# A change to a kernel

A Trainium2 kernel in raw Bass. Each change is traced through the code before it is run; then its result is given, and at the end why.

## The inputs

From the reference program:

~~~python
D_MODEL = 1024
BATCH = 1
SEQ = 256
DEPTH = 2
N_MIXERS = 2
N_GLA_LAYERS = (DEPTH + 1) // 2
N_DIFF_LAYERS = DEPTH // 2
RMS_EPS = 1e-6
GLA_HEADS = 4
GLA_DK = D_MODEL // 2 // GLA_HEADS
GLA_DV = D_MODEL // GLA_HEADS
GLA_GATE_RANK = 16
GLA_TAU = 16.0
GLA_CHUNK = 64
GLA_QK = GLA_HEADS * GLA_DK
GLA_V = GLA_HEADS * GLA_DV
GLA_IN = 2 * GLA_QK + 2 * GLA_V + GLA_GATE_RANK
DIFF_HEADS = D_MODEL // 128
DIFF_DH = 64
DIFF_DV = 2 * DIFF_DH
DIFF_QK = 2 * DIFF_HEADS * DIFF_DH
DIFF_VW = DIFF_HEADS * DIFF_DV
DIFF_IN = 2 * DIFF_QK + DIFF_VW
ROPE_DIMS = DIFF_DH // 4
ROPE_THETA = 500000.0
Q_BLOCK = 128
PEER_HEADS = 8
PEER_NKEYS = 128
PEER_N_EXPERTS = PEER_NKEYS * PEER_NKEYS
PEER_DKEY = 128
PEER_TOPK = 16
PEER_TOKEN_BLOCK = 128
kernel_name = "hybrid_gla_diffattn_peer"
_drawn_inputs = setup_inputs
def setup_inputs(seed: int = 0) -> dict:
    key = jax.random.key(seed)
    ks = jax.random.split(key, 24)
    f32 = jnp.float32
    D = D_MODEL
    def nrm(k, shape, scale):
        return jax.random.normal(k, shape, f32) * scale
    x = jax.random.normal(ks[0], (BATCH, SEQ, D), f32)
    positions = jnp.broadcast_to(jnp.arange(SEQ, dtype=jnp.int32)[None, :], (BATCH, SEQ))
    return {
        "x": x,
        "positions": positions,
        "norm_mix": 1.0 + nrm(ks[1], (DEPTH, D), 0.02),
        "norm_ffn": 1.0 + nrm(ks[2], (DEPTH, D), 0.02),
        "norm_final": 1.0 + nrm(ks[3], (D,), 0.02),
        "gla_w_in": nrm(ks[4], (N_GLA_LAYERS, D, GLA_IN), D ** -0.5),
        "gla_w_gate_up": nrm(ks[5], (N_GLA_LAYERS, GLA_GATE_RANK, GLA_QK), GLA_GATE_RANK ** -0.5),
        "gla_b_gate": nrm(ks[6], (N_GLA_LAYERS, GLA_QK), 0.1),
        "gla_norm": 1.0 + nrm(ks[7], (N_GLA_LAYERS, GLA_HEADS, GLA_DV), 0.02),
        "gla_w_out": nrm(ks[8], (N_GLA_LAYERS, GLA_V, D), GLA_V ** -0.5),
        "diff_w_in": nrm(ks[9], (N_DIFF_LAYERS, D, DIFF_IN), D ** -0.5),
        "diff_lambda_q1": nrm(ks[10], (N_DIFF_LAYERS, DIFF_DH), 0.1),
        "diff_lambda_k1": nrm(ks[11], (N_DIFF_LAYERS, DIFF_DH), 0.1),
        "diff_lambda_q2": nrm(ks[12], (N_DIFF_LAYERS, DIFF_DH), 0.1),
        "diff_lambda_k2": nrm(ks[13], (N_DIFF_LAYERS, DIFF_DH), 0.1),
        "diff_norm": 1.0 + nrm(ks[14], (N_DIFF_LAYERS, DIFF_HEADS, DIFF_DV), 0.02),
        "diff_w_out": nrm(ks[15], (N_DIFF_LAYERS, DIFF_VW, D), DIFF_VW ** -0.5),
        "peer_w_query": nrm(ks[16], (DEPTH, D, PEER_HEADS * 2 * PEER_DKEY), D ** -0.5),
        "peer_sub_keys": nrm(ks[17], (DEPTH, PEER_HEADS, 2, PEER_NKEYS, PEER_DKEY), PEER_DKEY ** -0.5),
        "peer_u": nrm(ks[18], (DEPTH, PEER_N_EXPERTS, D), D ** -0.5),
        "peer_v": nrm(ks[19], (DEPTH, PEER_N_EXPERTS, D), PEER_HEADS ** -0.5),
    }
def setup_inputs(seed=0):
    import zlib
    import numpy as np
    out = dict(_drawn_inputs(seed))
    spreads = {}
    factors = {'norm_final': 3.006, 'diff_lambda_q1': 6.422, 'diff_norm': 3.406}
    for name, (base, spread) in spreads.items():
        noise = np.random.default_rng([zlib.crc32(name.encode()), seed]).standard_normal(out[name].shape)
        drawn = base * np.exp(spread * noise) if base else spread * noise
        out[name] = __import__('jax').numpy.asarray(drawn.astype(out[name].dtype))
    for name, factor in factors.items():
        out[name] = (out[name] * factor).astype(out[name].dtype)
    return out
~~~

## The kernel

This version passes the check below. Parts that the changes do not touch are left out, as marked.

~~~python
import math
from contextlib import ExitStack
import numpy as np
import concourse.bass as bass
from concourse import mybir
P = 128
D = 1024
KD = D // P
SEQ = 256
NT = SEQ // P
EPS = 1e-6
NEG = -3.0e38
BANK = 512
GH, GDK, GDV, GCH, GRANK, GTAU = 4, 128, 256, 64, 16, 16.0
NCH = SEQ // GCH
DH, DDH, DDV = 8, 64, 128
ROPE, THETA = 16, 500000.0
PH, NK, TOPK = 8, 128, 16
HP = 2 * PH
SLOTS = PH * TOPK
PICKS = NT * SLOTS
NEXP = NK * NK
DIAGS = 8
LIST = 2 * TOPK
LISTS = SLOTS // LIST
TILES = 2 * NT
ROWS = TILES * SLOTS
FILL_NS = 1000
START = (0, 128, 256, 384)
BASE = (134, 262)
FINAL = 434
LANDED = 4
AHEAD = 7
TICKS = ROWS + LANDED + 4
IN_T, IN_STEP, TURN = 5, 0.65, 1.5
HEAD = 3
IN_END = [IN_T + KD * IN_STEP * (b + 1) + (TURN if b > 3 else 0) for b in range(6)]
ATT_T = IN_END[5] + TURN
NORM_O = ATT_T + (DH + 1) * HEAD + 1
OUT_T = NORM_O + 3
OUT_END = [OUT_T + 1 + KD * IN_STEP * (b + 1) for b in range(2)]
FFN_T = OUT_END[1] + 1
Q_T, Q_STEP = FFN_T + 4.5, 0.3
Q_END = [Q_T + 4 * KD * Q_STEP * (b + 1) for b in range(4)]
SEARCH_T, PAIR_T = Q_END[0] + 3, 16
SEARCH = [0, 17, 34, 52, 66, 84, 100, 112] + [t + SEARCH_T + PAIR_T * b for t in BASE for b in range(LISTS)]
SEARCH[10], SEARCH[11] = BASE[1] + 2, BASE[1] + IN_END[1] + 2
GATE_LAG, SETTLE_FIRST = 4, 5
FIVE_T = 11
ADD_T, HN2_T = (8, 13), 15
QUERY_T, QUERY_TICKS = {1: 11, 2: 20, 3: 28, 4: 42, 5: 57, 6: 74, 7: 90}, 14
TURN2_T = 24
UNITS = (("q", 0), ("q", 1), ("k", 0), ("k", 1), ("v", 0), ("v", 1), ("r", 0), ("r", 1), ("v", 2), ("out", 0),
         ("out", 1), ("v", 3), ("query", 0), ("scores", 0), ("r", 2), ("r", 3), ("out", 2), ("out", 3), ("query", 1), ("scores", 1), ("query", 2),
         ("query", 3), ("scores", 2), ("query", 4), ("scores", 3), ("query", 5), ("scores", 4),
         ("query", 6), ("scores", 5), ("query", 7), ("scores", 6), ("scores", 7))
def query_ticks(n):
# ... lines 58 to 73 stand in the diff
A_AT, A_ST, A_KN = (2560, 0), (3072, 512, 1536), 4096
A_QRY, A_SC = 2560, (3072, 3584, 0, 512)
A_HN, A_CAND, A_EQ = 26624, 28672, 29184
A_TS, A_TI, A_TIF, A_BS, A_BP, A_PAF, A_IJ, A_SM, A_GG = 24576, 24832, 25088, 25344, 25472, 25600, 25856, 26112, 26128
A_PA = A_TI
A_HALF = (0, 2048, 16384, 18432)
A_GAIN, A_DV, A_KT, A_KEYT1, A_FINAL = 22528, 26624, 28672, 30720, 30720
ROW = 2 * D
FIRST = ("spare", "raw0", "raw1", 6144, 4096)
EARLY = ("work0", "work1", "spare", "raw0", "raw1", 6144, 4096, "work2", "work3")
LATE = (8192, 10240, 12288, 14336, 20480, "spare", "raw0", "raw1", 6144, 4096)
def homes():
    home, turn, before, last, used = [], [], [], {}, {}
    for n in range(ROWS):
        if n < len(FIRST):
            at = FIRST[n]
        elif n < SLOTS:
            at = EARLY[(n - len(FIRST)) % len(EARLY)]
        else:
            at = LATE[(n - SLOTS) % len(LATE)]
        home.append(at)
        turn.append(used.get(at, 0))
        before.append(last.get(at, -1))
        used[at], last[at] = used.get(at, 0) + 1, n
    return home, turn, before
HOME, TURNS, BEFORE = homes()
ADDED = [n for n in range(16, 80, 6)]
SUMMED = [n for n in range(ROWS) if n not in ADDED]
def summed_to(n):
    return sum(k <= n for k in SUMMED)
def added_to(n):
    return sum(k <= n for k in ADDED)
def trunk_kernel(nc, x, x_t, gains_t, positions, norm_ffn, norm_final,
                 gla_in, gla_low, gla_w_gate_up, gla_out,
                 diff_in, lq1, lk1, lq2, lk2, diff_out,
                 peer_query, peer_keys_t, peer_uv, out):
    f32, f32r, bf16 = mybir.dt.float32, mybir.dt.float32r, mybir.dt.bfloat16
    i32, u32 = mybir.dt.int32, mybir.dt.uint32
    ALU, ACT, AX = mybir.AluOpType, mybir.ActivationFunctionType, mybir.AxisListType
    ctx = ExitStack()
    with ctx:
        def sb(name, shape, dt=f32):
            return ctx.enter_context(nc.sbuf_tensor(name, shape, dt))
        sems = {}
        def S(name):
            if name not in sems:
                sems[name] = ctx.enter_context(nc.semaphore(name))
            return sems[name]
        arena = sb("arena", [P, 32768])
        h = sb("h", [P, NT, D])
        hnT = sb("hnT", [P, NT, KD, P])
        raw = sb("raw", [P, 4, D])
        ident = sb("ident", [P, P])
        iota = sb("iota", [P, TOPK])
        causalT = sb("causalT", [P, P])
        causal_add = sb("causal_add", [P, P])
        hrows = sb("hrows", [P, NT, D])
        gains = sb("gains", [P, 36])
        stat = sb("stat", [P, 64])
        gate_up = hrows[0:GRANK, 1, 0:GH * GDK]
        gate_low = hrows[0:GRANK, 1, GH * GDK:GH * GDK + SEQ]
        pos_i = sb("pos_i", [P, NT], i32)
        w_glr = sb("w_glr", [P, KD, GRANK])
        g_e3 = sb("g_e3", [P, D])
        work = sb("work", [P, 8 * D])
        rt = sb("rt", [P, 576])
        spare = sb("spare", [P, ROW])
        bank_all = ctx.enter_context(nc.psum_tensor("banks", [P, 8 * BANK], f32))
        def bank(b, n=1):
            return bank_all[:, b * BANK:(b + n) * BANK]
        def ar(off, n):
            return arena[:, off:off + n]
        def unit_bank(kind, n):
            return 4 + (UNITS.index((kind, n)) + 1) % 4
        G_MIX, G_GLA, G_DIFF, G_BG = 0, 16, 24, 32
        ST_SS, ST_V, ST_Y, ST_T, ST_DEC = 0, 8, 16, 24, 32
        words = hnT[:].rearrange("p m k t -> p (m k t)")
        dots, acts, weights, places = (words[:, k * PICKS:(k + 1) * PICKS] for k in range(4))
        diags = g_e3
        def x1(unit, off=0, n=D):
# ... lines 154 to 178 left out
        def _(sp):
# ... lines 180 to 199 left out
            def load_halves(m, first, w, blocks):
                for j in range(2 * blocks):
                    n = 24 * m + first + j
# ... lines 203 to 223 left out
        def _(pool):
            pool.memset(ident[:], 0.0).then_inc(S("const0"), 1)
            pool.wait_ge(S("const0"), 1)
            pool.affine_select(out=ident[:], in_=ident[:], compare_op=ALU.not_equal, fill=1.0,
# ... lines 228 to 250 left out
            for n in range(ROWS):
# ... lines 252 to 255 left out
                elif n % LIST == 0:
                    pool.wait_ge(S("listed"), n // LIST + 1)
# ... lines 258 to 265 left out
                if BEFORE[n] in ADDED:
                    pool.wait_ge(S("v_added"), added_to(BEFORE[n]))
                elif BEFORE[n] >= 0:
                    pool.wait_ge(S("v_used"), summed_to(BEFORE[n]))
                o = n % PICKS
# ... lines 271 to 275 left out
        def _(pe):
# ... lines 277 to 337 left out
            def gla_scores():
                pe.wait_ge(S("klT_ready"), 1)
                for m in range(NT):
                    for hh in range(GH):
                        last = nc.tensor.transpose(bank(2 + m)[:, hh * P:(hh + 1) * P],
                                                   g_e4[:, hh * SEQ + m * P:hh * SEQ + (m + 1) * P], ident[:])
# ... lines 344 to 365 left out
            def gla_out(m):
# ... lines 367 to 382 left out
                last.then_inc(S("gla_o_done"), 1)
            def o_transposes(m):
                if m == 0:
                    pe.wait_ge(S("aT_ready"), NT)
                for k in range(KD):
# ... lines 388 to 390 left out
                    last = nc.tensor.transpose(bank_all[:, c:c + P], ar(A_R + m * D + k * P, P), ident[:])
                    if k % 4 == 3:
                        last.then_inc(S("o_transposed"), 1)
            def hn2_transposes(m):
                for k in range(KD):
                    if k % 4 == 0:
                        pe.wait_ge(S("hn2_ready"), 2 * m + k // 4 + 1)
                    last = nc.tensor.transpose(bank_all[:, 2 * BANK + k * P:2 * BANK + (k + 1) * P],
                                               hrows[:, m, k * P:(k + 1) * P], ident[:])
# ... lines 400 to 424 left out
            def expert_sum(n):
# ... lines 426 to 430 left out
                pe.wait_ge(S("diag_ready"), summed_to(n))
                wait_landed(pe, n)
                slot = (summed_to(n) - 1) % DIAGS
                for half in range(2):
                    last = nc.tensor.matmul(bank(2 * (tile % NT) + half),
                                            diags[:, slot * P:(slot + 1) * P],
                                            v_row(n)[:, half * 512:(half + 1) * 512],
                                            start=(n % SLOTS == 0), stop=(n % SLOTS == SLOTS - 1))
                    if n == ROWS - 1 and half == 0:
                        last.then_inc(S("half_summed"), 1)
                last.then_inc(S("v_used"), 1)
            summed = 0
            def at(t):
                nonlocal summed
                while summed < ROWS and SUM_T[summed] < int(t):
                    if summed not in ADDED:
                        expert_sum(summed)
                    summed += 1
# ... lines 449 to 461 left out
            def turn(src, b, done):
                for k in range(KD):
                    last = nc.tensor.transpose(bank_all[:, b * BANK + k * P:b * BANK + (k + 1) * P],
                                               src[:, k * P:(k + 1) * P], ident[:])
                last.then_inc(S(done), 1)
            def diff(m, t):
# ... lines 468 to 479 left out
                def attn_transposes(n):
# ... lines 481 to 483 left out
                    for kt in range(m + 1):
                        last = nc.tensor.transpose(bank(2 * m + n % 2)[:, kt * P:(kt + 1) * P],
                                                   x1(X_ATT, n % 2 * 256 + kt * P, P), ident[:])
# ... lines 487 to 496 left out
                first = m * DH
                for k in range(DH + 2):
                    at(t + HEAD * k)
                    if k < DH:
                        scores(first + k)
                    if k >= 2:
                        outputs(first + k - 2)
                    at(t + HEAD * k + 1)
                    if 1 <= k <= DH:
                        attn_transposes(first + k - 1)
            def layer1(m):
                t = BASE[m]
# ... lines 509 to 512 left out
                turn(x1(X_HX), 4, "mix_turned")
                at(t + IN_T)
                pe.wait_ge(S("mix_T"), m + 1)
                for b in range(6):
                    if b == 4:
                        at(t + IN_END[3])
                        pe.wait_ge(S("rope_ready"), 2 * m + 1)
                        turn(x1(X_Q), 6, "q_turned")
# ... lines 521 to 526 left out
                turn(x1(X_K), 6, "k_turned")
                at(t + ATT_T)
                pe.wait_ge(S("in1_evicted"), 6 * m + 6)
                pe.wait_ge(S("k_T"), m + 1)
                diff(m, t + ATT_T)
                at(t + OUT_T)
                pe.wait_ge(S("o1_rows"), m + 1)
                turn(x1(X_O), 6, "o1_turned")
# ... lines 535 to 540 left out
                turn(hrows[:, m, :], 6, "ffn1_turned")
                at(t + Q_T)
                pe.wait_ge(S("ffn1_T"), m + 1)
                for b in range(4):
                    query1(m, b, t + Q_END[b] - 4 * KD * Q_STEP)
                at(t + Q_END[3] + 1)
# ... lines 547 to 632 left out
        def _(act):
            A = nc.scalar.activation
# ... lines 635 to 639 left out
            def root(n, width):
                act.wait_ge(S("mean_ready"), n)
                A(stat[:, ST_T:ST_T + width], stat[:, ST_V:ST_V + width], ACT.Sqrt).then_inc(S("root_ready"), 1)
            def hx_rows():
                act.preload_act_table(ACT.Sqrt)
                act.wait_ge(S("x0_loaded"), 16)
                A(raw[:, 0, :], h[:, 0, :], ACT.Square, accum_out=stat[:, ST_SS:ST_SS + 1]
# ... lines 647 to 649 left out
            def gate_low_out():
                act.wait_ge(S("gate_inner_done"), 1)
                A(gate_low, bank(4)[0:GRANK, 0:SEQ], ACT.Copy).then_inc(S("gate_low_ready"), 1)
            def unit_out(kind, n, dst, function=ACT.Copy, scale=1.0):
                act.wait_ge(S(f"{kind}_done"), n + 1)
                A(dst, bank(unit_bank(kind, n)), function, scale=scale).then_inc(S(f"{kind}_out"), 1)
            def q_out(n):
                unit_out("q", n, ar(A_Q + n * 512, 512), scale=GDK ** -0.5)
            def k_out(n):
                unit_out("k", n, ar(A_K + n * 512, 512))
            def v_out(n):
                unit_out("v", n, ar(A_V + n * 512, 512))
            def r_out(n):
                unit_out("r", n, ar(A_R + n * 512, 512), ACT.Silu)
            def query_out(n):
                act.wait_ge(S("scores_done"), n)
                unit_out("query", n, ar(A_QRY, 512))
            def scores_out(n):
                if n >= 4:
                    act.wait_ge(S("listed"), n - 3)
                unit_out("scores", n, scores_of(n % 4))
            def first_query_out(half):
                act.wait_ge(S(("query0_half_done", "query_done")[half]), 1)
                A(ar(A_QRY + half * 256, 256), bank(unit_bank("query", 0))[:, half * 256:(half + 1) * 256], ACT.Copy
                  ).then_inc(S(("query0_half_out", "query_out")[half]), 1)
            def first_scores_out(half):
                if half == 0:
                    act.wait_ge(S("states_ready"), 2)
                act.wait_ge(S(("scores0_half_done", "scores_done")[half]), 1)
                A(scores_of(0)[:, half * 256:(half + 1) * 256],
                  bank(unit_bank("scores", 0))[:, half * 256:(half + 1) * 256], ACT.Copy
                  ).then_inc(S(("scores0_half_out", "scores_out")[half]), 1)
            def gla_abs():
                act.wait_ge(S("z_ready"), 1)
                A(g_t, g_z, ACT.Abs).then_inc(S("act_chain"), 1)
            def gla_exp():
                act.wait_ge(S("act_chain"), 1)
                A(g_t, g_t, ACT.Exp, scale=-1.0).then_inc(S("act_chain"), 1)
            def gla_ln():
                act.wait_ge(S("act_chain"), 2)
                A(g_t, g_t, ACT.Ln, bias=1.0).then_inc(S("ln_ready"), 1)
            def gla_exps():
                act.wait_ge(S("x1_ready"), 1)
                A(g_e1, g_x, ACT.Exp, scale=1 / GTAU).then_inc(S("exps_ready"), 1)
                act.wait_ge(S("exps_ready"), 1)
                A(g_e2, g_x, ACT.Exp, scale=-1 / GTAU).then_inc(S("exps_ready"), 1)
                A(g_e3[:], g_cum, ACT.Exp, scale=1 / GTAU).then_inc(S("exps_ready"), 1)
                last_cum = g_cum.rearrange("p (g c) -> p g c", c=GCH)[:, :, GCH - 1]
                A(stat[:, ST_DEC:ST_DEC + GH * NCH], last_cum, ACT.Exp, scale=1 / GTAU).then_inc(S("exps_ready"), 1)
                act.wait_ge(S("x2_ready"), 1)
                A(g_e4, g_t, ACT.Exp, scale=1 / GTAU).then_inc(S("exps_ready"), 1)
            def gla_keys():
                act.wait_ge(S("kn_transposed"), 1)
                A(ar(A_KN, 1024), bank(2, 2), ACT.Copy).then_inc(S("kn_ready"), 1)
            def squared(m):
                return ar(A_HN + D, D) if m else raw[:, 0, :]
            def o_squares(m):
                act.wait_ge(S("gla_o_done"), m + 1)
                for hh in range(GH):
                    last = A(squared(m)[:, hh * GDV:(hh + 1) * GDV],
                             bank_all[:, 2 * BANK + hh * GDV:2 * BANK + (hh + 1) * GDV], ACT.Square,
                             accum_out=stat[:, ST_SS + hh:ST_SS + hh + 1])
                last.then_inc(S("o_squares"), 1)
            def o_root(m):
                act.preload_act_table(ACT.Sqrt)
                root(2 + 2 * m, GH)
            def o_turned(m, ks):
                for k in ks:
                    act.wait_ge(S("o_transposed"), 2 * m + k // 4 + 1)
                    c = 2 * m * BANK + k * P
                    A(hnT[:, m, k, :], bank_all[:, c:c + P], ACT.Copy,
                      scale=gains[:, G_GLA + k:G_GLA + k + 1]).then_inc(S(("oT_low", "oT_high")[k // 4]), 1)
            def squares2(m):
                act.wait_ge(S("out_out"), 2 * m + 2)
                A(squared(m), h[:, m, :], ACT.Square, accum_out=stat[:, ST_SS:ST_SS + 1]
                  ).then_inc(S("squares_summed"), 1)
                root(3 + 2 * m, 1)
            def hn2_turned(m, half):
                act.wait_ge(S("hn2_transposed"), 2 * m + half + 1)
                A(ar(A_HN + m * D + half * 512, 512), bank(2 + half), ACT.Copy).then_inc(S("hn2T_ready"), 1)
            def sincos():
                act.wait_ge(S("angles_ready"), 1)
                A(rt[:, 0:64], rt[:, 0:64], ACT.Sin).then_inc(S("sincos_ready"), 1)
            def lam_exps():
                act.wait_ge(S("lam_dots"), 1)
                A(stat[:, 50:52], stat[:, 48:50], ACT.Exp).then_inc(S("lam_exps"), 1)
            def gate_exps(n):
                act.wait_ge(S("gate_args"), n + 1)
                gg = ar(A_GG + n * LIST % PICKS, LIST)
# ... lines 739 to 774 stand in the diff
                A(dst, src, ACT.Copy, scale=scale).then_inc(S(done), 1)
            def gained1(turned, m, b, gain, done):
                act.wait_ge(S(turned), m + 1)
                for k in range(KD):
                    last = A(x1(X_T, k * P, P), bank_all[:, b * BANK + k * P:b * BANK + (k + 1) * P], ACT.Copy,
                             scale=gains[:, gain + k:gain + k + 1])
                last.then_inc(S(done), 1)
            def squares1(n, m):
                A(x1(X_HX), h[:, m, :], ACT.Square, accum_out=stat[:, ST_SS:ST_SS + 1]
                  ).then_inc(S("squares_summed"), 1)
                root(n, 1)
            def exps(n, m):
                w = (m + 1) * P
                act.wait_ge(S("max_ready"), n + 1)
                if n >= 2:
                    act.wait_ge(S("attn_ready"), n - 1)
                for half in range(2):
                    last = A(x1(X_P, n % 2 * 512 + half * 256, w), x1(X_S, n % 2 * 512 + half * 256, w), ACT.Exp,
                             bias=stat[:, 52 + (n % 2) * 2 + half:53 + (n % 2) * 2 + half],
                             accum_out=stat[:, 56 + (n % 2) * 2 + half:57 + (n % 2) * 2 + half])
                last.then_inc(S("exp_ready"), 1)
            def diff(m, t):
                w, first = (m + 1) * P, m * DH
                for k in range(DH + 1):
                    at(t + HEAD * k + 2)
                    if k < DH:
                        exps(first + k, m)
                    if k > 0:
                        n = first + k - 1
                        act.wait_ge(S("attn_transposed"), n + 1)
                        if k > 2:
                            act.wait_ge(S("diff_o_done"), n - 1)
                        evicted(x1(X_ATT, 512 + n % 2 * 256, w), bank(2 * m + n % 2)[:, 0:w], "attnT_ready")
                at(t + HEAD * (DH + 1) + 1)
                act.wait_ge(S("diff_o_done"), first + DH)
                for hh in range(DH):
                    last = A(x1(X_SQ, hh * DDV, DDV), bank_all[:, 4 * BANK + hh * DDV:4 * BANK + (hh + 1) * DDV],
                             ACT.Square, accum_out=stat[:, ST_SS + hh:ST_SS + hh + 1])
                last.then_inc(S("o1_squares"), 1)
                root(7 + 3 * m, DH)
            def layer1(m):
                t = BASE[m]
                at(t)
                act.wait_ge(S("h_updated"), 2 * (m + 1))
                squares1(6 + 3 * m, m)
                at(t + 3)
                gained1("mix_turned", m, 4, G_MIX + KD, "mix_T")
                for b in range(6):
                    at(t + IN_END[b])
                    act.wait_ge(S("half_used"), 24 * m + 2 * (b + 1))
                    evicted(x1((X_Q, X_K)[b // 2], b % 2 * 512, 512) if b < 4 else ar(A_DV + m * D + b % 2 * 512, 512),
                            bank((6, 7, 4, 5, 4, 5)[b]), "in1_evicted", DDH ** -0.5 if b < 2 else 1.0)
                    if b == 4:
                        act.wait_ge(S("q_turned"), m + 1)
                        evicted(x1(X_QT), bank(6, 2), "q_T")
                act.wait_ge(S("k_turned"), m + 1)
                A(ar(A_KT, DH * SEQ).rearrange("p (h k) -> p h k", k=SEQ)[:, :, m * P:(m + 1) * P],
                  bank(6, 2).rearrange("p (h k) -> p h k", k=P), ACT.Copy).then_inc(S("k_T"), 1)
                diff(m, t + ATT_T)
                at(t + OUT_T)
                gained1("o1_turned", m, 6, G_DIFF, "o1_T")
                at(t + FFN_T)
                act.wait_ge(S("out1_added"), 2 * (m + 1))
                squares1(8 + 3 * m, m)
                at(t + FFN_T + 3)
                act.wait_ge(S("ffn1_turned"), m + 1)
                evicted(x1(X_T), bank(6, 2), "ffn1_T")
                for b in range(4):
                    at(t + Q_END[b])
                    act.wait_ge(S("half_used"), 24 * m + 16 + 2 * (b + 1))
                    evicted(x1(X_QRY, b * 512, 512), bank(4 + b), "qry1_evicted")
                    at(t + Q_END[b] + 2)
                    act.wait_ge(S("scores1_done"), 4 * m + b + 1)
                    evicted(x1(X_SC, b * 512, 512), bank(4 + b), "sc1_evicted")
            def rows_copied():
                act.wait_ge(S("ffn1_rows"), NT)
                act.wait_ge(S("sc1_evicted"), 4 * NT)
                A(bank(6, 2), hrows[:, NT - 1, :], ACT.Copy).then_inc(S("rows_copied"), 1)
            hx_rows()
            gate_low_out()
            sincos()
            gla_abs()
            gla_exp()
            lam_exps()
            q_out(0)
            gla_ln()
            q_out(1)
            gla_exps()
            k_out(0)
            k_out(1)
            v_out(0)
            gla_keys()
            v_out(1)
            act.preload_act_table(ACT.Silu)
            o_squares(0)
            r_out(0)
            o_root(0)
            act.preload_act_table(ACT.Silu)
            r_out(1)
            act.preload_act_table(ACT.Sqrt)
            o_turned(0, range(KD // 2))
            v_out(2)
            squares2(0)
            hn2_turned(0, 0)
            first_query_out(0)
            first_scores_out(0)
            first_query_out(1)
            first_scores_out(1)
            v_out(3)
            act.preload_act_table(ACT.Silu)
            r_out(2)
            at(1)
            o_squares(1)
            o_root(1)
            act.preload_act_table(ACT.Silu)
            r_out(3)
            o_turned(1, range(KD // 2))
            at(ADD_T[1] + 1)
            squares2(1)
            at(QUERY_T[1] + query_ticks(1))
            query_out(1)
            scores_out(1)
            at(QUERY_T[2] + query_ticks(2))
            query_out(2)
            at(TURN2_T + 1)
            hn2_turned(1, 0)
            hn2_turned(1, 1)
            for n in range(3, 4 * NT):
                at(QUERY_T[n] + 4)
                scores_out(n - 1)
                at(QUERY_T[n] + query_ticks(n))
                query_out(n)
            at(QUERY_T[7] + QUERY_TICKS + 2)
            scores_out(4 * NT - 1)
            for m in range(NT):
                layer1(m)
            rows_copied()
            at(FINAL)
            act.wait_ge(S("h_updated"), 6)
            squares1(12, 0)
            act.preload_act_table(ACT.Gelu)
            at(TICKS)
            act.preload_act_table(ACT.Sqrt)
            act.wait_ge(S("h_updated"), 7)
            A(x1(X_HX, 0, 512), h[:, 1, 0:512], ACT.Square, accum_out=stat[:, ST_SS:ST_SS + 1]
              ).then_inc(S("squares_summed"), 1)
            root(13, 1)
            act.wait_ge(S("out_ready"), 3)
            act.dma_start(out[0, P:2 * P, 512:1024], ar(A_FINAL + D + 512, 512)).then_inc(S("last_stored"), 16)
        @block.vector
        def _(dve):
            V = nc.vector
            chain = 0
            def link(ins):
                nonlocal chain
# ... lines 930 to 944 left out
            def hx_rows():
                link(V.memset(ar(A_HX + NT * P, P), 1.0))
                dve.wait_ge(S("x1_loaded"), 16)
                link(V.tensor_tensor_reduce(out=raw[:, 1, :], in0=h[:, 1, :], in1=h[:, 1, :], scale=1.0,
# ... lines 949 to 953 left out
                for m in range(NT):
                    V.tensor_scalar(ar(A_HX + m * P, P), ident[:], stat[:, ST_Y + m:ST_Y + m + 1], None, ALU.mult
# ... lines 956 to 1078 left out
            def lam_dots():
                dve.wait_ge(S("lam_loaded"), 64)
                for s in range(2):
                    link(V.tensor_tensor_reduce(out=rt[:, 512:576], in0=rt[:, 256 + 128 * s:320 + 128 * s],
                                                in1=rt[:, 320 + 128 * s:384 + 128 * s], scale=1.0, scalar=0.0,
# ... lines 1084 to 1101 left out
            def diff(m, t):
                w, first = (m + 1) * P, m * DH
# ... lines 1104 to 1118 left out
                def combined(n):
                    bf = n % 2
                    dve.wait_ge(S("exp_ready"), n + 1)
                    if n > first:
# ... lines 1123 to 1132 left out
                for k in range(DH + 1):
                    at(t + HEAD * k)
                    if k > 0:
                        combined(first + k - 1)
                    at(t + HEAD * k + 1)
                    if k < DH:
                        mask_and_max(first + k)
# ... lines 1140 to 1147 left out
            def mix_rows(m):
                t = BASE[m]
# ... lines 1150 to 1156 left out
            def turned(m, s):
                at(BASE[m] + IN_END[2 * s + 1] + 1)
                dve.wait_ge(S("in1_evicted"), 6 * m + 2 * s + 2)
                rope((X_Q, X_K)[s], m)
            def attended(m):
                t = BASE[m]
                diff(m, t + ATT_T)
# ... lines 1164 to 1182 left out
            def dot(n):
                wait_landed(dve, n)
                o = n % PICKS
                normed = hrows[:, o // SLOTS, :]
                if n >= ROWS - SLOTS:
                    dve.wait_ge(S("rows_copied"), 1)
                    normed = bank(6, 2)
                V.tensor_tensor_reduce(out=u_row(n), in0=u_row(n), in1=normed, scale=1.0,
                                       scalar=0.0, op0=ALU.mult, op1=ALU.add, accum_out=dots[:, o:o + 1]
                                       ).then_inc(S("u_dotted"), 1)
            def added(n):
                if added_to(n) > 1:
                    dve.wait_ge(S("v_added"), added_to(n) - 1)
                dve.wait_ge(S("weighted"), n + 1)
                o = n % PICKS
                V.scalar_tensor_tensor(out=h[:, 0, :], in0=v_row(n), scalar=weights[:, o:o + 1], in1=h[:, 0, :],
                                       op0=ALU.mult, op1=ALU.add).then_inc(S("v_added"), 1)
            ticks = settled = 0
            def at(t):
                nonlocal ticks, settled
                while ticks < int(t):
                    if 0 <= ticks - LANDED < ROWS:
                        dot(ticks - LANDED)
                    if ticks == ADD_T[0]:
                        add_out(1, 0)
                    if ticks == ADD_T[1]:
                        add_out(1, 1)
                    if ticks == HN2_T:
                        hn2_rows(1)
                    for n in ADDED:
                        if SUM_T[n] == ticks:
                            added(n)
                    while settled < TILES * LISTS and max(needed_at(settled) + GATE_LAG, SETTLE_FIRST) <= ticks:
                        settle(settled)
                        settled += 1
                    ticks += 1
            def tops(off, half, b):
                return ar(off + b * 4 * TOPK, 4 * TOPK).rearrange("p (h q k) -> p h q k", h=2, q=2)[:, :, half, :]
            def search(tile, b):
                t = SEARCH[tile * LISTS + b]
                at(t)
                first = tile % NT * SLOTS + b * LIST
                spent = 0
                latest = START[tile] + b * LIST - AHEAD
# ... lines 1227 to 1260 left out
                bs, bp, gg = A_BS + b * LIST, A_BP + b * LIST, A_GG + first
# ... lines 1262 to 1264 left out
                b3 = ar(bs, LIST).rearrange("p (g k) -> p g k", k=TOPK)
                g3 = ar(gg, LIST).rearrange("p (g k) -> p g k", k=TOPK)
                V.tensor_tensor(g3, b3, b3[:, :, 0:1].broadcast_to([P, 2, TOPK]), ALU.subtract
                                ).then_inc(S("gate_args"), 1)
                pa, paf, ij = A_PA + b * 4 * TOPK, A_PAF + b * 2 * LIST, A_IJ + b * 2 * LIST
                pu = ar(bp, LIST).bitcast(u32)
                V.tensor_scalar(ar(pa, LIST).bitcast(u32), pu, 4, None, ALU.logical_shift_right)
                step(V.tensor_scalar(ar(pa + LIST, LIST).bitcast(u32), pu, 15, None, ALU.bitwise_and))
                used(600)
                ordered()
                step(V.tensor_copy(ar(paf, 2 * LIST), ar(pa, 2 * LIST).bitcast(u32)))
                e3 = e.rearrange("p (s k) -> p s k", k=TOPK)
                e4 = e.rearrange("p (h s k) -> p h s k", h=2, s=TOPK)
                for half in range(2):
                    ordered()
                    step(V.tensor_tensor(e3, ar(paf + half * LIST, LIST).unsqueeze(2).broadcast_to([P, LIST, TOPK]),
                                         iota[:].unsqueeze(1).broadcast_to([P, LIST, TOPK]), ALU.is_equal))
# ... lines 1282 to 1287 left out
                    step(V.tensor_reduce(ar(ij + half * LIST, LIST), e3, AX.X, ALU.add))
                    used(600)
                ordered()
                step(V.tensor_scalar(ar(ij, LIST), ar(ij, LIST), float(NK), float(tile // NT * NEXP), ALU.mult, ALU.add))
                ordered()
                V.tensor_tensor(places[:, first:first + LIST].bitcast(i32), ar(ij, LIST), ar(ij + LIST, LIST),
                                ALU.add).then_inc(S("listed"), 1)
            def first_search(j):
# ... lines 1296 to 1320 left out
                last = V.tensor_tensor(ar(A_GG + c, TOPK), ar(bs, TOPK), ar(bs, 1).broadcast_to([P, TOPK]), ALU.subtract)
# ... lines 1322 to 1343 left out
            def settle(n):
                g3 = ar(A_GG + n * LIST % PICKS, LIST).rearrange("p (g k) -> p g k", k=TOPK)
# ... lines 1346 to 1351 left out
                V.tensor_tensor(g3, g3, ar(sm + 2, 2).unsqueeze(2).broadcast_to([P, 2, TOPK]), ALU.mult
                                ).then_inc(S("settled"), 1)
            def add_experts(tile):
                m = tile % NT
                dve.wait_ge(S("v_used"), summed_to((tile + 1) * SLOTS - 1))
                if tile == 0 and ADDED:
                    dve.wait_ge(S("v_added"), len(ADDED))
# ... lines 1359 to 1368 left out
            def final_rows():
                dve.wait_ge(S("half_summed"), 1)
                V.tensor_tensor(h[:, 1, 0:512], h[:, 1, 0:512], bank(2), ALU.add).then_inc(S("h_updated"), 1)
                dve.wait_ge(S("v_used"), summed_to(ROWS - 1))
                V.tensor_tensor(h[:, 1, 512:1024], h[:, 1, 512:1024], bank(3), ALU.add).then_inc(S("h_updated"), 1)
                dve.wait_ge(S("h_updated"), 8)
                link(V.tensor_tensor_reduce(out=x1(X_T, 0, 512), in0=h[:, 1, 512:1024], in1=h[:, 1, 512:1024], scale=1.0,
# ... lines 1376 to 1409 left out
            at(LANDED + 1)
# ... lines 1411 to 1442 left out
def kernel(**inputs):
# ... lines 1444 to 1463 left out
    for name in _INS:
        a = _np.ascontiguousarray(inputs[name])
        arrays[f"in_{name}_dram"] = a
        args.append(nc.dram_tensor(f"in_{name}_dram", a.shape, _mybir.dt.from_np(a.dtype), kind="ExternalInput").ap())
    for i, (shape, dtype) in enumerate(_OUTS):
        dt = _mybir.dt.from_np(_np.dtype(dtype))
        args.append(nc.dram_tensor(f"out_{i}_dram", shape, dt, kind="ExternalOutput").ap())
# ... lines 1471 to 1473 left out
~~~

## The check

Each version is built for the chip and then run in the instruction-level simulator with its race detector on. The run must end, and the outputs must be finite and agree with the reference within bounds. A version can fail by a data race, a semaphore race, a deadlock, NaN or inf, wrong values, a read of memory that it has not written, or a refusal by the build. The simulator fills memory that was never written with NaN and refuses most reads of bytes that still belong to an earlier tile.

## Change 1, to the kernel above

~~~diff
--- before.py
+++ after.py
@@ -58,16 +58,8 @@
     return 4 if n <= 2 else QUERY_TICKS
 def needed_at(n):
     return START[n // LISTS] + n % LISTS * LIST
-def groups():
-    out, n = [], 0
-    while n < ROWS:
-        narrow = all(not b + ATT_T - 2 <= n + LANDED < b + NORM_O + 2 for b in BASE)
-        size = 1 if n >= ROWS - 2 else 2 if narrow or n % 4 else 4
-        out.append((n, size))
-        n += size
-    return out
-GROUPS = groups()
-SUM_T = [first + size + LANDED + j for first, size in GROUPS for j in range(size)]
+SUM_LAG = 2
+SUM_T = [n + LANDED + SUM_LAG for n in range(ROWS)]
 WBLK = KD * 512
 A_Q, A_K, A_V, A_R, A_HX, A_KEYT = 24576, 25600, 26624, 28672, 28672, 30720
 A_WQ = 8192
@@ -739,36 +731,30 @@
                 A(gg, gg, ACT.Exp).then_inc(S("gate_exps"), 1)
                 act.preload_act_table(ACT.Gelu)
             ticks = acted = raised = 0
-            def expert_weights(g):
-                first, size = GROUPS[g]
-                o = first % PICKS
-                act.wait_ge(S("u_dotted"), first + size)
-                A(acts[:, o:o + size], dots[:, o:o + size], ACT.Gelu).then_inc(S("gelu_done"), 1)
-                act.wait_ge(S("settled"), first // LIST + 1)
-                act.wait_ge(S("gelu_done"), g + 1)
-                for n in range(first, first + size):
-                    o = n % PICKS
-                    A(weights[:, o:o + 1], acts[:, o:o + 1], ACT.Copy, scale=ar(A_GG + o, 1)
-                      ).then_inc(S("weighted"), 1)
-                for n in range(first, first + size):
-                    if n in ADDED:
-                        continue
-                    o, turn = n % PICKS, summed_to(n) - 1
-                    if n == 0:
-                        act.wait_ge(S("gla_o_done"), NT)
-                    if turn >= DIAGS:
-                        act.wait_ge(S("v_used"), turn - DIAGS + 1)
-                    act.wait_ge(S("weighted"), n + 1)
-                    A(diags[:, turn % DIAGS * P:(turn % DIAGS + 1) * P], ident[:], ACT.Copy, scale=weights[:, o:o + 1]
-                      ).then_inc(S("diag_ready"), 1)
+            def expert_weight(n):
+                o, turn = n % PICKS, summed_to(n) - 1
+                act.wait_ge(S("u_dotted"), n + 1)
+                A(acts[:, o:o + 1], dots[:, o:o + 1], ACT.Gelu).then_inc(S("gelu_done"), 1)
+                act.wait_ge(S("settled"), n // LIST + 1)
+                act.wait_ge(S("gelu_done"), n + 1)
+                A(weights[:, o:o + 1], acts[:, o:o + 1], ACT.Copy, scale=ar(A_GG + o, 1)).then_inc(S("weighted"), 1)
+                if n in ADDED:
+                    return
+                if n == 0:
+                    act.wait_ge(S("gla_o_done"), NT)
+                if turn >= DIAGS:
+                    act.wait_ge(S("v_used"), turn - DIAGS + 1)
+                act.wait_ge(S("weighted"), n + 1)
+                A(diags[:, turn % DIAGS * P:(turn % DIAGS + 1) * P], ident[:], ACT.Copy, scale=weights[:, o:o + 1]
+                  ).then_inc(S("diag_ready"), 1)
             def at(t):
                 nonlocal ticks, acted, raised
                 while ticks < int(t):
                     while raised < TILES * LISTS and needed_at(raised) <= ticks:
                         gate_exps(raised)
                         raised += 1
-                    while acted < len(GROUPS) and sum(GROUPS[acted]) - 1 + LANDED <= ticks:
-                        expert_weights(acted)
+                    while acted < ROWS and acted + LANDED <= ticks:
+                        expert_weight(acted)
                         acted += 1
                     ticks += 1
             def evicted(dst, src, done, scale=1.0):
~~~

### Trace

1. The diff, hunk by hunk.
- Hunk 1 removes `groups()`, `GROUPS` and the old `SUM_T`. It adds `SUM_LAG = 2` and `SUM_T = [n + LANDED + SUM_LAG ...]`, indexed by row 0..511. `SUM_T` is read by `at` on the tensor queue and by `added` scheduling on the vector queue.
- Hunk 2a replaces `expert_weights(g)` by `expert_weight(n)`. It touches `dots`, `acts`, `weights`, `diags`, and semaphores `u_dotted`, `gelu_done`, `settled`, `weighted`, `v_used`, `diag_ready`, `gla_o_done`.
- Hunk 2b changes the scalar `at` loop: row `acted` is taken once `acted + LANDED <= ticks`.

2. The new `SUM_T` is n + 6. The old value for a group of two was first+6 and first+7, also n + 6. For a group of four it was first+8+j = n + 8, and for the last two rows n + 5. Groups of four needed a row inside a window. ATT_T: IN_END[5] = 5 + 31.2 + 1.5 = 37.7, so ATT_T = 39.2, and NORM_O = 67.2. The first window is 171.2 <= n+4 < 203.2, so rows from 168 to about 199. The second is 128 rows later, from 296. Only those rows and 510, 511 change their sum tick, apart from any rows at a window's edge caught in a group of four.

3. Does the last sum still get issued? Row 511 has tick 517, against 516 before. TICKS = 512+4+4 = 520, and `SUM_T[summed] < int(t)` gives 517 < 520. The tensor queue's closing call is in the lines left out; TICKS leaves room for 517. Scalar: 511+4 = 515 <= 519, so `at(TICKS)` covers every row.

4. Semaphore counts of the new function.
- Row 0: waits `u_dotted` 1, Gelu gives `gelu_done` 1; waits `settled` 1 and `gelu_done` 1; `weighted` becomes 1; waits `gla_o_done` 2 and `weighted` 1; `diag_ready` 1.
- Row 16 is in ADDED: `weighted` 17, then return, with no `diag_ready`. `summed_to(16)` = 16, matching 16 diags for rows 0..15.
- Row 180: 11 rows are ADDED, so `summed_to(180)` = 170, turn = 169. It waits `v_used` 162 and writes slot 169 % 8 = 1. Turn 161 was slot 1's previous occupant and its sum is the 162nd.
- Row 511: `gelu_done` 512, `weighted` 512, `diag_ready` 501. The tensor side waits `diag_ready` at `summed_to(511)` = 501.
One `gelu_done` increment and one wait per row replace the per-group pair. The printed lines raise it only here, so each wait is met by a single increment.

5. Is same-queue read-after-write still guarded? Gelu writes `acts[:, o:o+1]`, guarded by `gelu_done` n+1 before the Copy. The Copy writes `weights[:, o]`, guarded by `weighted` n+1 before the diag. The Trainium skill's Vector engine page says a same-engine read-after-write needs a semaphore, the same rule extending to ScalarE accumulators used as a scale. These waits supply it. The scale operand `ar(A_GG + o, 1)` is ordered by `settled` n//32 + 1, the LIST of row n.

6. Do earlier writes hit live bytes? `acts` sits in `words`, columns 256..511 of hnT, inside hnT[:, 0]. Previously the first Gelu waited for `u_dotted` 2, now 1. Could a layer-0 out matmul still read hnT[:, 0]? `squares2(0)` waits `out_out` 2 on this same scalar queue before `at(14)`, which is the first `at` to reach tick 4; outputs of both out units of m=0 were therefore already evicted. Row 0's diag lands in `g_e3`, still guarded by `gla_o_done` NT. In the second lap, row 256 reuses column 0. Its dot waits for its landed row, whose gather waits for use of the row before it in that slot, row 246. That sum followed row 0's Gelu and weight on the scalar queue. Closed.

7. Can taking a row one tick earlier deadlock? Scalar `at(T)` now takes rows up to T-5, whose `dot` is at vector tick T-1. Before, a half-full group stayed behind, so odd T is where something changes.
- Tick 4: row 0 waits `settled` 1, which the vector queue reaches at tick 5 (SETTLE_FIRST). Both old tick 5 and new tick 4 lie in the single `at(14)`, after `at(1)`, so scalar order around it is unchanged. `gate_exps(0)` ran at tick 0.
- `at(15)`: row 10 is new there. `dot(10)` is tick 14. Its slot 6144 was row 3's, summed at tick 9, which the tensor queue takes by the time of QUERY_T[1] = 11. Vector tick 13 (`add_out`) needs no scalar item after `at(14)`; `hn2_rows(1)` is tick 15 and `squares2(1)` is already issued.
- `at(25)`: row 20, dot at tick 24, slot of row 11, summed at tick 17.
- `at(61)`: row 56, dot at tick 60; search 4, which needs `scores_out(4)`, starts only at 66, and search 3 at 52 needs scores issued at 46.

8. List boundaries: row 32k at scalar tick 32k+4 waits `settled` k+1. The vector queue settles k at `needed_at(k) + GATE_LAG` = 32k+4, the same tick. Does that settle wait on a later scalar item? `gate_exps(k)` is raised at scalar tick 32k, four ticks earlier, and within a tick the exps come before weights. It closes with no cycle.

9. The attention windows, where sums come two ticks sooner. With T = t+3k on the tensor queue, rows up to T-7 need diags made at scalar tick T-3. The scalar queue covers that tick at its point t+3(k-1)+2 = T-1. Items before that point are `exps` and `evicted` issued at T-4: they need `mask_and_max` from T-5 and `attn_transposes` from T-5. Neither needs the tensor point T. For point T+1 the needed tick is T-2, still within `at(T-1)`'s `ticks < T-1`.
On the other side scalar T = t+3k+2 needs `dot(T-5)` at vector tick T-1, taken in the vector call `at(T+1)`, before `combined(k)`, so the scalar `exps(k)` follows and `combined` waits for it. `mask_and_max(k)` was issued earlier at T-1. No cycle.

10. Gather ring: LATE has 10 homes. `dot(n)` at tick n+4 needs row n-10 summed, now at tick n-4 rather than n-2 at worst, so slack grows in windows. `added(n)` for rows 16..76 keeps tick n+6 and waits `weighted` n+1 from scalar tick n+4.

11. PSUM: sums use `bank(2 * (tile % NT) + half)`. Rows 168..199 are tile 1, banks 2 and 3, while `diff(0)` transposes into banks 0 and 1. Rows 296 onwards are tile 2, banks 0 and 1, while `diff(1)` uses 2 and 3. Score and output banks are partly in left-out lines, but the printed evictions use 4..7. Sums moved earlier by two ticks stay in their own banks. The tile edges, rows 127, 255 and 383, keep ticks 133, 261 and 389.

12. Legality: `[P,1]` Gelu and Copy operands existed already as groups of size 1 at rows 510 and 511. More Exp/Gelu alternation costs table loads, which is time, not values.

13. Weighing: no fault found. The riskiest new access is the scalar queue's earlier wait per row on `settled` and `u_dotted`, which could have closed a cycle. It is closed by `needed_at(settled) + GATE_LAG` landing on the same tick with its `gate_exps` four ticks before. The remaining doubt is in the left-out waits. The forecast is a pass.

Verdict before the run: it passes the check (chance of passing: 86 in 100).

### Result

The version deadlocked.

~~~text
DeadlockException: Deadlock detected!
simulate(): machine quiescent with 13 timeline(s) still parked — deadlock:
  Core 0: DVE waits for ACT, ACT waits for DVE.
  Core 0: DVE is stuck at I-12619 (CustomDveAnt, kernel.py:1176): rows_copied (Sem245) is 0 and must be >= 1. ACT I-9150 (Activation, kernel.py:838) would add 1, but comes 7 instructions after I-9139, where ACT is stuck.
  Core 0: ACT is stuck at I-9139 (Activation, kernel.py:737): u_dotted (Sem236) is 384 and must be >= 385. DVE I-13681 (ISA, kernel.py:1176) would add 1, but comes 1 instruction after I-12619, where DVE is stuck; 127 more instructions would add to it.
  Core 0: SP is stuck at I-171 (DMACopy, kernel.py:210): out_ready (Sem126) is 0 and 
~~~

## Trying a fix

The message shows a cycle: ACT's Gelu waits for `u_dotted` 385 with 384 counted, so it is row 384's; DVE's `dot(384)` waits for `rows_copied` 1, which ACT raises only later. SP's `out_ready` line is cut. `Q_END[3]` is 125.5, so `layer1(1)` calls `at(262 + 125.5 + 2)`, taking ticks through 388. The new line `acted + LANDED <= ticks` takes row 384 at 388; formerly group (384, 2) needed 389 and stayed behind. But `rows_copied()` follows `layer1(1)` and the last score eviction. This repair is to keep ACT below row `ROWS - SLOTS` = 384 until that copy. Capping this call at 388 stops at row 383, as before. The preceding call reaches only 387, and `layer1(0)` only 261; delaying every row would disturb other points.

~~~diff
--- before.py
+++ after.py
@@ -830,5 +830,5 @@
                     act.wait_ge(S("half_used"), 24 * m + 16 + 2 * (b + 1))
                     evicted(x1(X_QRY, b * 512, 512), bank(4 + b), "qry1_evicted")
-                    at(t + Q_END[b] + 2)
+                    at(min(t + Q_END[b] + 2, ROWS - SLOTS + LANDED))
                     act.wait_ge(S("scores1_done"), 4 * m + b + 1)
                     evicted(x1(X_SC, b * 512, 512), bank(4 + b), "sc1_evicted")
~~~

With the cap, ACT performs the last score eviction and `rows_copied` before row 384, so DVE's `dot(384)` can run. No `gate_exps` is due at tick 388, and the cap binds nowhere else. `at(FINAL)` then takes rows through 429, the same boundary as with pairs; `at(TICKS)` takes the rest. Semaphore totals stay unchanged. The main remaining risk is the tail's left-out tensor lines, where rows 510 and 511 have sums one tick later; a pass is likely. Chance of passing: 88 in 100.

The patched version passed the check.

The run confirms that the cap on this one call removes the cycle and that nothing behind it fails the check; the patched version was not run on a chip. The patch cures the fault. It gives up only row 384's place in that call: the row is taken in `at(FINAL)`, as before the change, while one row per step and the new `SUM_T` stay. The printed lines show no other place to mend.

## Why change 1 failed

The rule that decides the case is in the code: two in-order queues must not each wait for an increment that the other issues behind its own wait. Before the change, the pairing protected these lines, since the same call at 389.5 met a pair that was not yet due. The capped call puts the last eviction and `rows_copied()` ahead of row 384 again, so the cycle is removed rather than hidden from the check. A chip would hang as well (not run); the Trainium skill's page on debugging hangs lists unsatisfiable semaphore waits as a cause.

The trace in hindsight. Step 7 asked the right question, "Can taking a row one tick earlier deadlock?", and saw that odd T is where something changes. That holds for the pairs; where groups of four stood, an even T can take a new row too. It then sampled `at(15)`, `at(25)` and `at(61)` and stopped at row 56. The late odd call, which `int` turns into `at(389)`, was never evaluated.

Step 9 covered only the attention windows. Step 8 tested list boundaries, row 384 among them, against `settled` alone. None of the three asked whether `dot(n)` on the vector queue can itself wait for something later on the scalar queue. Step 8's "It closes with no cycle" is false for row 384: in vector tick 388 `dot(384)` is issued before `settle(12)`, so that settle also stands behind the `rows_copied` wait.

The condition `if n >= ROWS - SLOTS:` in `dot` was printed, and so was the call order of `layer1(m)` and `rows_copied()`. Evaluating `Q_END[3]` for t = 262 would have shown the cycle before the run.

Step 13 rests its claim that the cycle is closed on the timing of `settle`, so it fails with step 8. The semaphore counts of step 4 hold.

To carry over. When a change makes one queue take paced work a tick earlier, evaluate every pacing call at which a new row enters, including the last ones. For that row, follow the producer's waits, the conditional ones too, and check that none of them needs, directly or through another queue, an increment that the first queue issues behind its new wait.
